# A change to a kernel

A Trainium2 kernel in Tile. Each change is traced through the code before it is run; then its result is given, and at the end why.

## The reference

~~~python
import math
import jax, jax.numpy as jnp
from jax import lax
import numpy as np
D_MODEL = 1024
BATCH = 1
SEQ = 512
DEPTH = 2
DEC_BATCH = 8
DEC_SEQ = 4
PAST_LEN = 4096
PAGE_SIZE = 128
N_RET_HEADS = 4
HD_QK = 128
HD_V = 256
D_RET_QK = N_RET_HEADS * HD_QK
D_RET_V = N_RET_HEADS * HD_V
D_CONV = 1024
CONV_W = 3
D_FF = 2816
CHUNK = 128
ROPE_BASE = 10000.0
NORM_EPS = 1e-6
N_NORMS = 6
IN_SIZES = (D_RET_QK, D_RET_QK, D_RET_V, D_RET_V, D_CONV, D_CONV, D_CONV, 2 * D_MODEL)
N_IN = sum(IN_SIZES)
kernel_name = "retention_shortconv_gated_hybrid_step"
def rmsnorm(x, g):
    xf = x.astype(jnp.float32)
    y = xf * lax.rsqrt(jnp.mean(xf * xf, axis=-1, keepdims=True) + NORM_EPS)
    return (y * g.astype(jnp.float32)).astype(x.dtype)
def head_rmsnorm(x):
    xf = x.astype(jnp.float32)
    return (xf * lax.rsqrt(jnp.mean(xf * xf, axis=-1, keepdims=True) + NORM_EPS)).astype(x.dtype)
def swiglu(x, w_up, w_down):
    gate, up = jnp.split(x @ w_up, 2, axis=-1)
    return (jax.nn.silu(gate) * up) @ w_down
def rotary(x, pos):
    d = x.shape[-1]
    half = d // 2
    inv_freq = ROPE_BASE ** (-(jnp.arange(half, dtype=jnp.float32) * 2.0 / d))
    ang = pos.astype(jnp.float32)[:, None] * inv_freq[None, :]
    cos = jnp.cos(ang)[None, :, None, :]
    sin = jnp.sin(ang)[None, :, None, :]
    xf = x.astype(jnp.float32)
    x1, x2 = xf[..., :half], xf[..., half:]
    return jnp.concatenate([x1 * cos - x2 * sin, x2 * cos + x1 * sin], axis=-1).astype(x.dtype)
def log_gammas():
    gam = 1.0 - jnp.exp(jnp.linspace(math.log(1.0 / 32), math.log(1.0 / 512), N_RET_HEADS, dtype=jnp.float32))
    return jnp.log(gam)
def retention(q, k, v, s0):
    B, T, H, _ = q.shape
    C = math.gcd(T, CHUNK)
    n = T // C
    lg = log_gammas()
    idx = jnp.arange(C, dtype=jnp.float32)
    diff = idx[:, None] - idx[None, :]
    dmat = jnp.where(diff[None] >= 0, jnp.exp(jnp.maximum(diff, 0.0)[None] * lg[:, None, None]), 0.0)
    xi = jnp.exp((idx[:, None] + 1.0) * lg[None, :])[None, :, :, None]
    zeta = jnp.exp((C - 1.0 - idx)[:, None] * lg[None, :])[None, :, :, None]
    g_chunk = jnp.exp(C * lg)[None, :, None, None]
    def to_chunks(t):
        return t.astype(jnp.float32).reshape(B, n, C, H, t.shape[-1]).transpose(1, 0, 2, 3, 4)
    def step(s, blk):
        qc, kc, vc = blk
        scores = jnp.einsum('bihd,bjhd->bhij', qc, kc) * dmat[None]
        inner = jnp.einsum('bhij,bjhe->bihe', scores, vc)
        cross = jnp.einsum('bihd,bhde->bihe', qc, s) * xi
        s_new = g_chunk * s + jnp.einsum('bjhd,bjhe->bhde', kc * zeta, vc)
        return s_new, inner + cross
    s_fin, o = lax.scan(step, s0.astype(jnp.float32), (to_chunks(q), to_chunks(k), to_chunks(v)))
    o = o.transpose(1, 0, 2, 3, 4).reshape(B, T, H, HD_V)
    return o.astype(v.dtype), s_fin.astype(s0.dtype)
def short_conv(a, buf, w):
    T = a.shape[1]
    full = jnp.concatenate([buf.astype(a.dtype), a], axis=1)
    z = sum(w[i] * full[:, i:i + T] for i in range(CONV_W))
    return z, full[:, -(CONV_W - 1):]
def mixer(u, pos, s0, buf0, w_in, conv_w, w_ret_out, w_conv_out, w_o):
    B, T, _ = u.shape
    proj = u @ w_in
    cuts = [int(c) for c in np.cumsum(IN_SIZES)[:-1]]
    q, k, v, g, bg, cg, xc, gates = jnp.split(proj, cuts, axis=-1)
    q = rotary(q.reshape(B, T, N_RET_HEADS, HD_QK), pos)
    k = rotary(k.reshape(B, T, N_RET_HEADS, HD_QK), pos) * (HD_QK ** -0.5)
    v = v.reshape(B, T, N_RET_HEADS, HD_V)
    o, s_new = retention(q, k, v, s0)
    o = head_rmsnorm(o).reshape(B, T, D_RET_V)
    o_ret = (jax.nn.silu(g) * o) @ w_ret_out
    z, buf_new = short_conv(cg * xc, buf0, conv_w)
    o_conv = (bg * z) @ w_conv_out
    gate_r, gate_c = jnp.split(jax.nn.sigmoid(gates), 2, axis=-1)
    merged = gate_r * o_ret + gate_c * o_conv
    return merged @ w_o, s_new, buf_new
def layer(x, pos, s0, buf0, norms, w_ffn1_up, w_ffn1_down, w_in, conv_w, w_ret_out, w_conv_out, w_o,
          w_ffn2_up, w_ffn2_down):
    h = x + 0.5 * rmsnorm(swiglu(rmsnorm(x, norms[0]), w_ffn1_up, w_ffn1_down), norms[1])
    m, s_new, buf_new = mixer(rmsnorm(h, norms[2]), pos, s0, buf0, w_in, conv_w, w_ret_out, w_conv_out, w_o)
    h = h + rmsnorm(m, norms[3])
    h = h + 0.5 * rmsnorm(swiglu(rmsnorm(h, norms[4]), w_ffn2_up, w_ffn2_down), norms[5])
    return h, s_new, buf_new
def setup_inputs(seed: int = 0) -> dict:
    key = jax.random.key(seed)
    ks = jax.random.split(key, 16)
    f32 = jnp.float32
    def nrm(k, shape, scale):
        return jax.random.normal(k, shape, f32) * scale
    return {
        "x_prompt": nrm(ks[0], (BATCH, SEQ, D_MODEL), 1.0),
        "x_sample": nrm(ks[1], (DEC_BATCH, DEC_SEQ, D_MODEL), 1.0),
        "state_ret": nrm(ks[2], (DEPTH, DEC_BATCH, N_RET_HEADS, HD_QK, HD_V), 1.0),
        "state_conv": nrm(ks[3], (DEPTH, DEC_BATCH, CONV_W - 1, D_CONV), 0.5),
        "norms": 1.0 + nrm(ks[4], (DEPTH, N_NORMS, D_MODEL), 0.05),
        "w_ffn1_up": nrm(ks[5], (DEPTH, D_MODEL, 2 * D_FF), D_MODEL ** -0.5),
        "w_ffn1_down": nrm(ks[6], (DEPTH, D_FF, D_MODEL), D_FF ** -0.5),
        "w_in": nrm(ks[7], (DEPTH, D_MODEL, N_IN), D_MODEL ** -0.5),
        "conv_w": nrm(ks[8], (DEPTH, CONV_W, D_CONV), CONV_W ** -0.5),
        "w_ret_out": nrm(ks[9], (DEPTH, D_RET_V, D_MODEL), D_RET_V ** -0.5),
        "w_conv_out": nrm(ks[10], (DEPTH, D_CONV, D_MODEL), D_CONV ** -0.5),
        "w_o": nrm(ks[11], (DEPTH, D_MODEL, D_MODEL), D_MODEL ** -0.5),
        "w_ffn2_up": nrm(ks[12], (DEPTH, D_MODEL, 2 * D_FF), D_MODEL ** -0.5),
        "w_ffn2_down": nrm(ks[13], (DEPTH, D_FF, D_MODEL), D_FF ** -0.5),
    }
def reference(x_prompt, x_sample, state_ret, state_conv, norms, w_ffn1_up, w_ffn1_down, w_in, conv_w,
              w_ret_out, w_conv_out, w_o, w_ffn2_up, w_ffn2_down):
    pos_p = jnp.arange(SEQ, dtype=jnp.int32)
    pos_s = PAST_LEN + jnp.arange(DEC_SEQ, dtype=jnp.int32)
    yp, ys = x_prompt, x_sample
    sp_list, bp_list, ss_list, bs_list = [], [], [], []
    for l in range(DEPTH):
        params = (norms[l], w_ffn1_up[l], w_ffn1_down[l], w_in[l], conv_w[l], w_ret_out[l], w_conv_out[l],
                  w_o[l], w_ffn2_up[l], w_ffn2_down[l])
        s0_p = jnp.zeros((BATCH, N_RET_HEADS, HD_QK, HD_V), x_prompt.dtype)
        b0_p = jnp.zeros((BATCH, CONV_W - 1, D_CONV), x_prompt.dtype)
        yp, sp, bp = layer(yp, pos_p, s0_p, b0_p, *params)
        ys, ss, bs = layer(ys, pos_s, state_ret[l], state_conv[l], *params)
        sp_list.append(sp); bp_list.append(bp); ss_list.append(ss); bs_list.append(bs)
    ret_state_prompt = jnp.stack(sp_list)
    conv_state_prompt = jnp.stack(bp_list)
    ret_state_sample = jnp.stack(ss_list)
    conv_state_sample = jnp.stack(bs_list)
    return (yp, ys, ret_state_prompt, conv_state_prompt, ret_state_sample, conv_state_sample)
_drawn_inputs = setup_inputs
def setup_inputs(seed=0):
    import zlib
    import numpy as np
    out = dict(_drawn_inputs(seed))
    spreads = {}
    factors = {}
    for name, (base, spread) in spreads.items():
        noise = np.random.default_rng([zlib.crc32(name.encode()), seed]).standard_normal(out[name].shape)
        drawn = base * np.exp(spread * noise) if base else spread * noise
        out[name] = __import__('jax').numpy.asarray(drawn.astype(out[name].dtype))
    for name, factor in factors.items():
        out[name] = (out[name] * factor).astype(out[name].dtype)
    return out
~~~

## The kernel

This version passes the check below. Parts that the changes do not touch are left out, as marked.

~~~python
import math
from contextlib import ExitStack
import numpy as np
import concourse.bass as bass
import concourse.tile as tile
from concourse import mybir
F32 = mybir.dt.float32
F32R = mybir.dt.float32r
AF = mybir.ActivationFunctionType
ALU = mybir.AluOpType
DM = 1024
SEQ = 512
# ... lines 13 to 16 left out
NT = SEQ + NS
HALF = NT // 2
# ... lines 19 to 21 left out
DV = 256
DFF = 2816
P = 128
KT = DM // P
FT = DFF // P
PARTS = [(0, 8), (8, 15), (15, 22)]
EPS = 1e-6
QK_SCALE = DQK ** -0.5
C_COS, C_SIN, C_XI, C_DM = 0, 544, 1088, 1600
C_ID, C_SEL = 2112, 2240
C_ZETA, C_ZS, C_MS, C_MB, C_NEG = 2368, 2372, 2388, 2516, 2524
C_END = 2528
I_Q, I_K, I_V, I_G, I_BG, I_CG, I_XC, I_GR, I_GC = 0, 4, 8, 16, 24, 32, 40, 48, 56
RAW_BUFS = 3
HL_BUFS = 6
LOOK = 4
U_BUFS = 47
T_BUFS = 12
TAIL = 5
# ... lines 41 to 49 stand in the diff
    gam = np.float32(1.0) - np.exp(lin.astype(np.float64)).astype(np.float32)
    return np.log(gam.astype(np.float64)).astype(np.float32)
def f32exp(x):
    return np.exp(x.astype(np.float32).astype(np.float64)).astype(np.float32)
def constant_table():
    c = np.zeros((P, C_END), np.float32)
    half = DQK // 2
    inv = np.power(np.float32(10000.0), -(np.arange(half, dtype=np.float32) * np.float32(2.0) / np.float32(DQK)))
    pos = np.concatenate([np.arange(SEQ), np.tile(PAST + np.arange(TS), NB)]).astype(np.float32)
    ang = (pos[:, None] * inv[None, :].astype(np.float32)).astype(np.float32).astype(np.float64)
    cos, sin = np.cos(ang).astype(np.float32).T, np.sin(ang).astype(np.float32).T
    c[:half, C_COS:C_COS + NT] = cos
    c[half:, C_COS:C_COS + NT] = cos
    c[:half, C_SIN:C_SIN + NT] = sin
    c[half:, C_SIN:C_SIN + NT] = -sin
    lg = log_gammas()
# ... lines 66 to 84 left out
class Job:
    def __init__(self, w, mv, evac, before=None, after=None):
        self.w, self.mv, self.evac, self.before, self.after = w, mv, evac, before, after
class Trunk:
    def __init__(self, ctx, tc, a):
# ... lines 90 to 93 left out
        self.wp = ctx.enter_context(tc.tile_pool(name="wts", bufs=1))
        self.pp = ctx.enter_context(tc.tile_pool(name="psum", bufs=1, space=bass.MemoryType.PSUM))
        self.uid = 0
        self.jobs = []
        self.n_loaded = self.n_prepped = 0
        self.raw, self.hl = {}, {}
# ... lines 100 to 106 left out
    def t(self, s, dt=F32):
        return self.tp.tile([P, HALF], dt, tag="t", name=self.name(s))
    def ps(self):
        return self.pp.tile([P, 512], F32, tag="mm", bufs=4, name=self.name("mm"))
    def misc(self):
        return self.pp.tile([P, 512], F32, tag="misc", bufs=4, name=self.name("misc"))
    def c(self, at, n, rows=P):
        return self.const[:rows, at:at + n]
    def hs(self, half):
        return slice(half * HALF, (half + 1) * HALF)
    def load(self, upto):
        while self.n_loaded < min(upto, len(self.jobs)):
            w = self.jobs[self.n_loaded].w
            n = w.shape[1]
            r = self.wp.tile([P, 1024], F32, tag="raw", bufs=RAW_BUFS, name=self.name("raw"))
            self.nc.sync.dma_start(out=r[:, :n], in_=w)
            self.raw[self.n_loaded] = (r, n)
            self.n_loaded += 1
    def prep_hi(self):
        i = self.n_prepped
        self.load(i + 1)
        r, n = self.raw.pop(i)
        hi = self.wp.tile([P, 1024], F32R, tag="whi", bufs=HL_BUFS, name=self.name("whi"))
        lo = self.wp.tile([P, 1024], F32R, tag="wlo", bufs=HL_BUFS, name=self.name("wlo"))
        self.nc.scalar.activation(out=hi[:, :n], in_=r[:, :n], func=AF.Copy)
        self.hl[i] = (hi, lo)
        self.n_prepped += 1
        def prep_lo(eng):
            eng.tensor_tensor(out=lo[:, :n], in0=r[:, :n], in1=hi[:, :n].bitcast(F32), op=ALU.subtract)
            self.load(i + 1 + RAW_BUFS)
        return prep_lo
    def prep(self, upto):
        while self.n_prepped < min(upto, len(self.jobs)):
            self.prep_hi()(self.nc.vector)
    def mm(self, ps, w, x, start, stop):
        self.nc.tensor.matmul(out=ps[:, :HALF], lhsT=w, rhs=x, start=start, stop=stop)
    def step(self, i, k, nk, mv, banks):
        hi, lo = self.hl[i]
        ks = slice(k * P, (k + 1) * P)
        xh, xl = mv
        for half, ps in banks:
            self.mm(ps, hi[:, ks], xh[:, self.hs(half)], k == 0, False)
            self.mm(ps, hi[:, ks], xl[:, self.hs(half)], False, False)
        for half, ps in banks:
            self.mm(ps, lo[:, ks], xh[:, self.hs(half)], False, k == nk - 1)
        self.clock += 3 * len(banks) * 0.1157
    def run(self, i):
        j = self.jobs[i]
        self.prep(i + 1 + LOOK)
        if j.before:
            j.before()
        mv = j.mv()
        banks = [(0, self.ps()), (1, self.ps())]
        for k, m in enumerate(mv):
            self.step(i, k, len(mv), m, banks)
            self.tick()
        for half, ps in banks:
            self.evac(j, half, ps)
        if j.after:
            j.after()
    def evac(self, j, half, ps):
        rest = j.evac(half, ps)
        if rest:
            rest()
    def tick(self, drain=False):
        while self.side and (drain or self.clock - self.side_at >= self.side[0][0]):
            self.side.pop(0)[1]()
    def square_sum(self, acc, half, src, f, later=None):
        nc = self.nc
        if f == 0:
            nc.scalar.activation(out=acc[:, self.hs(half)], in_=src, func=AF.Square)
# ... lines 178 to 180 left out
        a = acc[:, self.hs(half)]
        if f < KT - 1:
            nc.gpsimd.tensor_tensor(out=a, in0=a, in1=q, op=ALU.add)
            return
        def last():
            nc.vector.scalar_tensor_tensor(out=a, in0=q, scalar=EPS * DM / P, in1=a, op0=ALU.add, op1=ALU.add)
        if later is None:
            last()
        else:
            later.append(last)
    def urgent(self):
        return self.tc.high_priority(offset=URGENT)
    def rstd(self, acc, half, out, d):
        nc = self.nc
        ps = self.misc()
        nc.tensor.matmul(out=ps[:, :HALF], lhsT=self.ones, rhs=acc[:, self.hs(half)], start=True, stop=True)
        self.clock += 0.457
        y, q = self.t("y0"), self.t("yq")
        with self.urgent():
            nc.scalar.activation(out=y, in_=ps[:, :HALF], func=AF.Abs_reciprocal_sqrt, scale=1.0 / d)
            nc.scalar.activation(out=q, in_=y, func=AF.Square)
            nc.vector.scalar_tensor_tensor(out=q, in0=ps[:, :HALF], scalar=-0.5 / d, in1=q, op0=ALU.mult, op1=ALU.mult)
            nc.vector.scalar_tensor_tensor(out=out[:, self.hs(half)], in0=q, scalar=1.5, in1=y, op0=ALU.add, op1=ALU.mult)
    def split(self, hi, lo, x, sl):
        self.nc.scalar.activation(out=hi[:, sl], in_=x[:, sl], func=AF.Copy)
        self.nc.vector.tensor_tensor(out=lo[:, sl], in0=x[:, sl], in1=hi[:, sl].bitcast(F32), op=ALU.subtract)
    def gain(self, l, n, f):
        return self.par[:, (l * 6 + n) * KT + f:(l * 6 + n) * KT + f + 1]
    def ffn_jobs(self, ph):
# ... lines 210 to 212 left out
        jobs = []
        ph["y"] = {}
        for pi, (p0, p1) in enumerate(PARTS):
            hh = {}
            def pair(i, hh=hh):
                st = {}
                def mv():
                    return list(zip(ph["xh"], ph["xl"]))
                def ev_gate(half, ps):
                    g = st[half] = self.t("sg")
                    nc.vector.tensor_tensor(out=g, in0=ps[:, :HALF], in1=ph["r"][:, self.hs(half)], op=ALU.mult)
                    return lambda: nc.scalar.activation(out=g, in_=g, func=AF.Silu)
                def ev_up(half, ps):
                    if half == 0:
                        hh[i] = (self.u("hh", F32R), self.u("hl", F32R))
                    s = self.hs(half)
                    t = self.t("tu")
                    nc.vector.tensor_tensor(out=t, in0=ps[:, :HALF], in1=ph["r"][:, s], op=ALU.mult)
                    hi, lo = hh[i]
                    def rest():
                        nc.vector.tensor_tensor(out=t, in0=t, in1=st[half], op=ALU.mult)
                        nc.scalar.activation(out=hi[:, s], in_=t, func=AF.Copy)
                        nc.vector.tensor_tensor(out=lo[:, s], in0=t, in1=hi[:, s].bitcast(F32), op=ALU.subtract)
                    return rest
                return [Job(up[l, n, i], mv, ev_gate), Job(up[l, n, FT + i], mv, ev_up)]
            for i in range(p0, p1):
                jobs += pair(i)
            def dn(m, pi=pi, p0=p0, p1=p1, hh=hh):
                last = pi == len(PARTS) - 1
                def mv():
                    return [hh[i] for i in range(p0, p1)]
                def ev(half, ps):
                    s = self.hs(half)
                    if pi == 0:
                        if half == 0:
                            ph["y"][m] = self.u("y")
                        nc.scalar.activation(out=ph["y"][m][:, s], in_=ps[:, :HALF], func=AF.Copy)
                    else:
                        y = ph["y"][m][:, s]
                        nc.vector.tensor_tensor(out=y, in0=ps[:, :HALF], in1=y, op=ALU.add)
                        if last:
                            self.y_stats(ph, m, half)
                return Job(down[l, n, m, :, p0 * P:p1 * P], mv, ev)
            jobs += [dn(m) for m in range(KT)]
        return jobs
    def y_stats(self, ph, m, half):
        if m == 0 and half == 0:
            ph["yacc"] = self.u("yacc")
        later = ph.setdefault("last", []) if half else None
        self.square_sum(ph["yacc"], half, ph["y"][m][:, self.hs(half)], m, later)
    def mix_jobs(self, ph):
# ... lines 264 to 266 left out
        jobs = []
# ... lines 268 to 270 left out
        def mv():
            return list(zip(ph["xh"], ph["xl"]))
        def rot(half, ps, dst, s):
# ... lines 274 to 277 left out
            nc.vector.scalar_tensor_tensor(out=d, in0=ps[:, :HALF], scalar=s, in1=cr[:, sl], op0=ALU.mult, op1=ALU.mult)
            for o, i in ((slice(64, 128), slice(0, 64)), (slice(0, 64), slice(64, 128))):
                nc.vector.scalar_tensor_tensor(out=t[o, :], in0=ps[i, :HALF], scalar=s, in1=sr[i, sl],
                                               op0=ALU.mult, op1=ALU.mult)
            nc.vector.tensor_tensor(out=d, in0=d, in1=t, op=ALU.add)
        def head(h):
# ... lines 284 to 292 left out
            def ev_v(e):
                def ev(half, ps):
                    if half == 0:
                        st["v"][e] = self.u("v")
                    s = self.hs(half)
                    nc.vector.tensor_tensor(out=st["v"][e][:, s], in0=ps[:, :HALF], in1=ph["r"][:, s], op=ALU.mult)
                return ev
            def ev_g(e):
                def ev(half, ps):
                    if half == 0:
                        st["sg"][e] = self.u("sg")
                    s = self.hs(half)
                    g = st["sg"][e][:, s]
                    nc.vector.tensor_tensor(out=g, in0=ps[:, :HALF], in1=ph["r"][:, s], op=ALU.mult)
                    nc.scalar.activation(out=g, in_=g, func=AF.Silu)
                return ev
# ... lines 309 to 311 left out
            return [Job(w[l, I_Q + h], mv, ev_q), Job(w[l, I_K + h], mv, ev_k),
                    Job(w[l, I_V + 2 * h], mv, ev_v(0)), Job(w[l, I_V + 2 * h + 1], mv, ev_v(1)),
                    Job(w[l, I_G + 2 * h], mv, ev_g(0)), Job(w[l, I_G + 2 * h + 1], mv, ev_g(1), after=go)]
        def conv(f):
            st = {}
            def ev_cg(half, ps):
                t = st[half] = self.t("cg")
                nc.vector.tensor_tensor(out=t, in0=ps[:, :HALF], in1=ph["r2"][:, self.hs(half)], op=ALU.mult)
            def ev_xc(half, ps):
                if half == 0:
                    A = st["A"] = self.u("A")
                    S = st["S"] = self.tp.tile([P, NB, 6], F32, tag="as", bufs=2, name=self.name("as"))
                    nc.gpsimd.memset(A[:, 0:2], 0.0)
                    nc.gpsimd.tensor_copy(S[:, :, 0:2], ph["sc"][:, f])
                A, S = st["A"], st["S"]
                t = st[half]
                n = HALF if half == 0 else SEQ - HALF
                nc.vector.tensor_tensor(out=A[:, 2 + half * HALF:2 + half * HALF + n], in0=ps[:, :n], in1=t[:, :n],
                                        op=ALU.mult)
                if half == 1:
                    nc.vector.tensor_tensor(out=S[:, :, 2:6], in0=ps[:, n:HALF].rearrange("p (b j) -> p b j", j=TS),
                                            in1=t[:, n:HALF].rearrange("p (b j) -> p b j", j=TS), op=ALU.mult)
                    z = st["z"] = self.u("z")
                    zs = z[:, SEQ:NT].rearrange("p (b j) -> p b j", j=TS)
                    cw = [self.cw[:, (l * 3 + i) * KT + f:(l * 3 + i) * KT + f + 1] for i in range(3)]
                    nc.scalar.activation(out=z[:, :SEQ], in_=A[:, 0:SEQ], func=AF.Copy, scale=cw[0])
                    nc.scalar.activation(out=zs, in_=S[:, :, 0:4], func=AF.Copy, scale=cw[0])
                    for i in (1, 2):
                        nc.vector.scalar_tensor_tensor(out=z[:, :SEQ], in0=A[:, i:i + SEQ], scalar=cw[i],
# ... lines 341 to 343 left out
                    nc.gpsimd.tensor_copy(ph["cs"][:, f, 0:2], A[:, SEQ:SEQ + 2])
                    nc.gpsimd.tensor_copy(ph["cs"][:, f, 2:18].rearrange("p (b j) -> p b j", j=2), S[:, :, 4:6])
            def ev_bg(half, ps):
                s = self.hs(half)
                t = self.t("bg")
                nc.vector.tensor_tensor(out=t, in0=ps[:, :HALF], in1=ph["r"][:, s], op=ALU.mult)
# ... lines 350 to 354 left out
            return [Job(w[l, I_CG + f], mv, ev_cg), Job(w[l, I_XC + f], mv, ev_xc), Job(w[l, I_BG + f], mv, ev_bg)]
        def split_bz(f):
            bzhl[f] = (self.u("bh", F32R), self.u("bl", F32R))
            self.split(*bzhl[f], bz.pop(f), slice(0, NT))
        def split_ret(f):
            rhl[f] = (self.u("rh", F32R), self.u("rl", F32R))
            self.split(*rhl[f], ret.pop(f), slice(0, NT))
        def out_pair(m, wi, wo, hl, last):
            st = {}
            def ev_gate(half, ps):
# ... lines 365 to 368 left out
                nc.vector.tensor_tensor(out=g, in0=ps[:, :HALF], in1=ph["r"][:, s], op=ALU.mult)
                nc.scalar.activation(out=g, in_=g, func=AF.Sigmoid)
            def ev_out(half, ps):
                s = self.hs(half)
                g = st["g"][:, s]
                nc.vector.tensor_tensor(out=g, in0=ps[:, :HALF], in1=g, op=ALU.mult)
                if not last:
                    rm[m] = st["g"]
                    return
                if half == 0 and (m < 3 or m == KT - 1):
# ... lines 379 to 384 left out
            return [Job(w[l, wi + m], mv, ev_gate), Job(wo[l, m], lambda: [hl[f] for f in range(KT)], ev_out)]
# ... lines 386 to 388 left out
        def ready_ret():
            self.tick(drain=True)
            for f in range(KT):
# ... lines 392 to 395 left out
        def ready_merged():
            for m in range(3, KT - 1):
                mhl[m] = (self.u("mh", F32R), self.u("ml", F32R))
                self.split(*mhl[m], rm.pop(m), slice(0, NT))
        def wo(m):
            def ev(half, ps):
                if half == 0:
                    ph["y"][m] = self.u("y")
                nc.scalar.activation(out=ph["y"][m][:, self.hs(half)], in_=ps[:, :HALF], func=AF.Copy)
                self.y_stats(ph, m, half)
            return Job(a["w_o"][l, m], lambda: [mhl[f] for f in range(KT)], ev)
        def out_states():
            nc.gpsimd.dma_start(out=a["conv_out"][l], in_=ph["cs"])
        for h in range(NH):
            jobs += head(h)
        first = len(jobs)
        for f in range(3):
            jobs += conv(f)
        jobs[first].before = square_r
        first = len(jobs)
        for m in range(KT):
            jobs += out_pair(m, I_GR, a["w_ret_out"], rhl, False)
        jobs[first].before = ready_ret
        first = len(jobs)
        for f in range(3, KT):
            jobs += conv(f)
        jobs[first].before = ready_conv
        jobs[-1].after = out_states
        for m in range(KT):
            jobs += out_pair(m, I_GC, a["w_conv_out"], bzhl, True)
        jobs[-1].before = ready_merged
        jobs += [wo(m) for m in range(KT)]
        return jobs
    def mix_start(self, ph):
        nc, l = self.nc, ph["l"]
        ph["cosr"], ph["sinr"] = self.u("cosr"), self.u("sinr")
        ph["sc"] = self.tp.tile([P, KT, NB, 2], F32, tag="sc", bufs=1, name=self.name("sc"))
        ph["cs"] = self.tp.tile([P, KT, 18], F32, tag="cs", bufs=1, name=self.name("cs"))
        nc.gpsimd.dma_start(out=ph["sc"], in_=self.a["state_conv"][l])
    def mix_tables(self, ph, half):
        nc, s = self.nc, self.hs(half)
        r = ph["r"][:, s]
        nc.vector.tensor_tensor(out=ph["cosr"][:, s], in0=r, in1=self.c(C_COS, NT)[:, s], op=ALU.mult)
        nc.vector.tensor_tensor(out=ph["sinr"][:, s], in0=r, in1=self.c(C_SIN, NT)[:, s], op=ALU.mult)
    def retention(self, ph, st):
# ... lines 441 to 446 left out
        S = slice(SEQ, NT)
# ... lines 448 to 450 left out
        def every_b(at):
            return self.c(at, TS).unsqueeze(1).to_broadcast([P, NB, TS])
# ... lines 453 to 458 left out
        nc.vector.tensor_tensor(out=k4[:, :, 1], in0=kb, in1=k4[:, :, 0].bitcast(F32), op=ALU.subtract)
        for e in range(2):
# ... lines 461 to 463 left out
            nc.vector.tensor_tensor(out=v4[:, 1], in0=vb, in1=v4[:, 0].bitcast(F32), op=ALU.subtract)
# ... lines 465 to 470 left out
        nc.vector.tensor_tensor(out=qm[:, :, NS:NS + TS], in0=bj(qx), in1=qm[:, :, 0:TS].bitcast(F32), op=ALU.subtract)
# ... lines 472 to 474 left out
        def split_state(g):
            hi, lo = d["hl", g] = self.u("s0h", F32R, [P, 2, DV]), self.u("s0l", F32R, [P, 2, DV])
            nc.scalar.activation(out=hi, in_=d["s0", g], func=AF.Copy)
            nc.vector.tensor_tensor(out=lo, in0=d["s0", g], in1=hi.bitcast(F32), op=ALU.subtract)
        load_state(0)
        load_state(1)
        def s_transposes():
            ps = self.misc()
# ... lines 483 to 487 left out
            nc.scalar.activation(out=d["v4"][:, 0:DV], in_=ps[:, P:3 * P], func=AF.Copy)
            nc.scalar.activation(out=d["kps"][:, 0:P], in_=ps[:, 0:P], func=AF.Copy)
# ... lines 490 to 494 left out
        def s_scores():
            ps = self.misc()
# ... lines 497 to 506 left out
        def s_group(g):
            px, py = self.misc(), self.misc()
            hi, lo = d.pop(("hl", g))
            n = 0
            for b in range(2):
                lhsT = self.qm[:, (2 * g + b) * P:(2 * g + b + 1) * P]
                for x in (hi, lo):
# ... lines 514 to 522 left out
            if g == 0:
                nc.scalar.activation(out=oc, in_=px[:64, :DV], func=AF.Copy)
            else:
                nc.vector.tensor_tensor(out=oc, in0=px[:64, :DV], in1=oc, op=ALU.add)
            s0 = d.pop(("s0", g))
# ... lines 528 to 536 left out
        def p_tk():
            ps = self.misc()
# ... lines 539 to 542 left out
            nc.scalar.activation(out=d["kn"][:, :SEQ], in_=ps, func=AF.Copy, scale=self.c(C_ZETA + h, 1))
        def p_tv(i):
            ps = self.misc()
            for c in range(2):
                for e in range(2):
                    at = (2 * i + c) * P
                    nc.tensor.transpose(ps[:, (2 * c + e) * P:(2 * c + e + 1) * P], v[e][:, at:at + P], ident)
            self.clock += 0.44
            d["vn", i] = self.u("vn")
            nc.scalar.activation(out=d["vn", i][:, :SEQ], in_=ps, func=AF.Copy)
        def p_scores():
            ps = self.misc()
            for c in range(4):
                cs = slice(c * P, (c + 1) * P)
# ... lines 557 to 566 left out
        def vn(c, e0, e1):
            at = (c % 2) * DV
            return d["vn", c // 2][:, at + e0:at + e1]
        def state(c):
            return d["S", (c - 1) // 2][:, ((c - 1) % 2) * DV:((c - 1) % 2 + 1) * DV]
        def p_states(i):
            ps = self.misc()
# ... lines 574 to 587 left out
        def p_out(e):
            ps = self.misc()
            for c in range(4):
                cs = slice(c * P, (c + 1) * P)
# ... lines 592 to 598 left out
            nc.scalar.activation(out=d["o", e][:, :SEQ], in_=ps, func=AF.Copy)
        def s_out():
            ps = self.misc()
# ... lines 602 to 605 left out
            d["acc"] = self.u("hacc")
            q1 = self.u("hsq")
            for e in range(2):
                nc.scalar.activation(out=d["o", e][:, S], in_=ps[:, e * P:e * P + NS], func=AF.Copy)
            nc.scalar.activation(out=d["acc"], in_=d["o", 0], func=AF.Square)
            nc.scalar.activation(out=q1, in_=d["o", 1], func=AF.Square)
            nc.vector.scalar_tensor_tensor(out=d["acc"], in0=q1, scalar=EPS * DV / P, in1=d["acc"],
                                           op0=ALU.add, op1=ALU.add)
            for e in range(2):
                nc.gpsimd.tensor_tensor(out=sg[e], in0=d["o", e], in1=sg[e], op=ALU.mult)
        def h_norm():
            rh = self.u("rh")
            for half in range(2):
                self.rstd(d["acc"], half, rh, DV)
            for e in range(2):
                nc.vector.tensor_tensor(out=sg[e], in0=sg[e], in1=rh, op=ALU.mult)
                ph["ret"][2 * h + e] = sg[e]
            d.clear()
        self.side_at = self.clock
        self.side += [(1.5, s_transposes), (3.0, p_tk), (4.5, s_scores), (6.0, lambda: p_tv(0)), (7.5, lambda: s_group(0)),
                      (9.0, lambda: p_tv(1)), (11.5, lambda: s_group(1)), (13.0, p_scores), (15.5, lambda: s_group(2)),
                      (17.0, lambda: p_states(0)), (19.5, lambda: s_group(3)), (21.0, lambda: p_states(1)),
                      (24.0, lambda: p_out(0)), (26.5, lambda: p_out(1)), (29.0, s_out), (34.0, h_norm)]
    def run_part(self, i, half, mid=None, at=0, ps=None):
        mv = self.jobs[i].mv()
        ps = self.ps() if ps is None else ps
        for k, m in enumerate(mv):
            self.step(i, k, len(mv), m, [(half, ps)])
            if mid and k == at:
                mid()
        return ps
    def gpost(self, ph, f):
        at = (ph["l"] * 3 + ph["pre"] // 2) * KT + f
        return self.gp[:, at:at + 1]
    def pre_tiles(self, nxt):
        nxt["acc"], nxt["r"] = self.u("acc"), self.u("r")
        nxt["xh"] = [self.u("xh", F32R) for _ in range(KT)]
        nxt["xl"] = [self.u("xl", F32R) for _ in range(KT)]
    def pre_hi(self, nxt, f, half):
        s = self.hs(half)
        self.nc.scalar.activation(out=nxt["xh"][f][:, s], in_=self.x[:, f, s], func=AF.Copy,
                                  scale=self.gain(nxt["l"], nxt["pre"], f))
    def pre_lo(self, nxt, f, half):
        s = self.hs(half)
        self.nc.vector.scalar_tensor_tensor(
            out=nxt["xl"][f][:, s], in0=self.x[:, f, s], scalar=self.gain(nxt["l"], nxt["pre"], f),
            in1=nxt["xh"][f][:, s].bitcast(F32), op0=ALU.mult, op1=ALU.subtract)
    def pre_sum(self, nxt, f, half):
        self.square_sum(nxt["acc"], half, self.x[:, f, self.hs(half)], f)
    def chain(self, ev, at, ph, nxt, half):
        nc, s = self.nc, self.hs(half)
        ts = {}
        def scale(f):
            t = ts[f] = self.t("yg")
            nc.vector.scalar_tensor_tensor(out=t, in0=ph["y"][f][:, s], scalar=self.gpost(ph, f), in1=ph["ry"][:, s],
                                           op0=ALU.mult, op1=ALU.mult)
        def add(f):
            x = self.x[:, f, s]
            nc.vector.tensor_tensor(out=x, in0=x, in1=ts.pop(f), op=ALU.add)
            if nxt is None:
                nc.sync.dma_start(out=self.a["y"][f, :, s], in_=x)
        for f in range(KT):
            t = at + STEP * f
            ev(t, lambda f=f: scale(f))
            ev(t + STEP + 0.4, lambda f=f: add(f))
# ... lines 671 to 677 stand in the diff
        def step(k):
            for n in range(3):
                self.step(i0 + n, k, KT, (nxt["xh"][k], nxt["xl"][k]), [(half, banks[n])])
        def part(n):
            banks.append(self.run_part(i0 + n, half, ps=self.misc() if n == 4 else None))
        for k in range(KT):
            ev(at + k * d / KT * 3, lambda k=k: step(k))
        for n in range(3, HEAD):
            ev(at + n * d, lambda n=n: part(n))
        return banks
    def boundary(self, ph, nxt, i):
        nc, script = self.nc, []
        def ev(t, fn):
# ... lines 691 to 720 stand in the diff
            self.head_rest(nxt, i + TAIL)
    def play(self, script):
        E = mybir.EngineType
        with self.tc.manual_schedule(engines={E.DVE, E.Activation, E.Pool}):
            for _, _, fn in sorted(script, key=lambda e: e[:2]):
                fn()
    def later_prep(self, ev, hi, lo, eng):
        d = []
        ev(hi, lambda: d.append(self.prep_hi()))
        ev(lo, lambda: d[0](eng))
    def head_script(self, ev, nxt, i0):
        nc = self.nc
# ... lines 733 to 763 stand in the diff
        hl = self.hl
        for n in range(3):
            hl[n] = (self.wp.tile([P, 1024], F32R, tag="whi", bufs=HL_BUFS, name=self.name("whi")),
# ... lines 767 to 801 stand in the diff
        nc.sync.dma_start(out=self.cw, in_=a["conv_w"])
        for l in range(DEPTH):
            for n, s in ((0, 0.5), (1, 1.0), (2, 0.5)):
                src = self.par[:, (l * 6 + 2 * n + 1) * KT:(l * 6 + 2 * n + 2) * KT]
                nc.vector.tensor_scalar(out=self.gp[:, (l * 3 + n) * KT:(l * 3 + n + 1) * KT], in0=src, scalar1=s,
                                        scalar2=None, op0=ALU.mult)
    def trunk(self):
        nc, a = self.nc, self.a
        lg = log_gammas()
        self.g_chunk = f32exp(np.float32(P) * lg)
        self.g_sample = f32exp(np.float32(TS) * lg)
        self.const = self.cp.tile([P, C_END], F32, tag="ct", name="ct")
        self.par = self.cp.tile([P, DEPTH * 6 * KT], F32, tag="par", name="par")
        self.cw = self.cp.tile([P, DEPTH * 3 * KT], F32, tag="cw", name="cw")
        self.gp = self.cp.tile([P, DEPTH * 3 * KT], F32, tag="gp", name="gp")
        self.qm = self.cp.tile([P, NB * (P + TS)], F32R, tag="qm", name="qm")
        self.l1 = self.cp.tile([P, P], F32R, tag="l1", name="l1")
        self.x = self.cp.tile([P, KT, NT], F32, tag="x", name="x")
# ... lines 820 to 824 left out
        for l in range(DEPTH):
            phases += [dict(kind="ffn", l=l, n=0, pre=0), dict(kind="mix", l=l, pre=2), dict(kind="ffn", l=l, n=1, pre=4)]
        for ph in phases:
            starts.append(len(self.jobs))
            self.jobs += self.mix_jobs(ph) if ph["kind"] == "mix" else self.ffn_jobs(ph)
        starts.append(len(self.jobs))
        self.begin(phases[0])
        for n, ph in enumerate(phases):
            i1 = starts[n + 1]
            for i in range(starts[n] + HEAD, i1 - TAIL):
                self.run(i)
            self.boundary(ph, phases[n + 1] if n + 1 < len(phases) else None, i1 - TAIL)
# ... lines 837 to 846 left out
def kernel(**inputs):
# ... lines 848 to 850 left out
    x = np.concatenate([i["x_prompt"].reshape(SEQ, DM), i["x_sample"].reshape(NS, DM)], 0)
    arrays = {
        "x": np.ascontiguousarray(x.T).reshape(KT, P, NT),
        "state_ret": np.ascontiguousarray(i["state_ret"]),
        "state_conv": np.ascontiguousarray(
            i["state_conv"].reshape(DEPTH, NB, 2, KT, P).transpose(0, 4, 3, 1, 2)),
        "norms": np.ascontiguousarray(i["norms"].reshape(DEPTH * 6 * KT, P).T),
        "conv_w": np.ascontiguousarray(i["conv_w"].reshape(DEPTH * 3 * KT, P).T),
# ... lines 859 to 866 left out
    outs = {
        "y": (KT, P, NT),
        "ret_p": (DEPTH, NH, DQK, DV),
        "ret_s": (DEPTH, NB, NH, DQK, DV),
        "conv_out": (DEPTH, P, KT, 18),
    }
    nc = bacc.Bacc("TRN2", target_bir_lowering=False, num_devices=1)
    dram = {n: nc.dram_tensor("in_" + n, v.shape, F32, kind="ExternalInput").ap() for n, v in arrays.items()}
    for n, s in outs.items():
        dram[n] = nc.dram_tensor("out_" + n, s, F32, kind="ExternalOutput").ap()
# ... lines 877 to 879 left out
    y = np.ascontiguousarray(got["y"].reshape(DM, NT).T)
    cs = got["conv_out"].transpose(0, 3, 2, 1).reshape(DEPTH, 18, DM)
    return (
        y[:SEQ].reshape(1, SEQ, DM),
        y[SEQ:].reshape(NB, TS, DM),
        got["ret_p"].reshape(DEPTH, 1, NH, DQK, DV),
        np.ascontiguousarray(cs[:, :2]).reshape(DEPTH, 1, 2, DM),
        got["ret_s"],
        np.ascontiguousarray(cs[:, 2:]).reshape(DEPTH, NB, 2, DM),
    )
~~~

## The check

Each version is built for the chip and then run in the instruction-level simulator with its race detector on. The run must end, and the outputs must be finite and agree with the reference within bounds. A version can fail by a data race, a semaphore race, a deadlock, NaN or inf, wrong values, a read of memory that it has not written, or a refusal by the build. The simulator fills memory that was never written with NaN and refuses most reads of bytes that still belong to an earlier tile. Tile gives a tile its slot at its first write; tiles of one tag take their slots in the order in which the code first writes them, while other ready work may be reordered; a deadlock over slots is found when the kernel is built.

## Change 1, to the kernel above

~~~diff
--- before.py
+++ after.py
@@ -41,9 +41,11 @@
 HEAD = 5
 MM = 0.1157
 STEP = 1.2
-CHAIN_A = 3.8
-ONES_B = 1.7
+CHAIN_A = 3.2
+LAST_B = 1.2
+ONES_B = 3.3
 CHAIN_B = 3.9
+SUM_LAG = 3.0
 URGENT = 300
 def log_gammas():
     lin = np.linspace(math.log(1.0 / 32), math.log(1.0 / 512), NH, dtype=np.float32)
@@ -671,7 +673,7 @@
             if nxt is not None:
                 ev(t + STEP + 0.8, lambda f=f: self.pre_hi(nxt, f, half))
                 ev(t + 2 * STEP + 0.8, lambda f=f: self.pre_lo(nxt, f, half))
-                ev(t + STEP + 1.2, lambda f=f: self.pre_sum(nxt, f, half))
+                ev(t + STEP + (1.2 if half else SUM_LAG), lambda f=f: self.pre_sum(nxt, f, half))
     def head_part(self, ev, at, nxt, i0, half):
         banks = [self.ps() for _ in range(3)]
         d = KT * 3 * MM
@@ -691,30 +693,30 @@
             script.append((t, len(script), fn))
         mvs = [self.jobs[i + n].mv() for n in range(TAIL)]
         d = len(mvs[0]) * 3 * MM
+        tb = -d * TAIL
         banks = {}
         self.prep(i + HL_BUFS)
         self.tc.keep_in_program_order(nc.scalar.preload_act_table(AF.Abs_reciprocal_sqrt))
         ph["ry"] = self.u("ry")
         def part(n, half):
-            banks[n, half] = self.run_part(i + n, half)
+            mid = (lambda: self.rstd(ph["yacc"], 0, ph["ry"], DM)) if half == 1 and n == 0 else None
+            banks[n, half] = self.run_part(i + n, half, mid, 4)
         for half in range(2):
             at = -d * TAIL * (2 - half)
             for n in range(TAIL):
                 ev(at + d * n, lambda n=n, half=half: part(n, half))
                 ev(at + d * (n + 1) + 0.1, lambda n=n, half=half: self.evac(self.jobs[i + n], half, banks[n, half]))
-        tb = -d * TAIL
-        ev(tb + 0.5, lambda: self.rstd(ph["yacc"], 0, ph["ry"], DM))
         if nxt is not None:
             self.pre_tiles(nxt)
         self.chain(ev, tb + CHAIN_A, ph, nxt, 0)
-        ev(1.0, lambda: ph["last"].pop()())
+        ev(LAST_B, lambda: ph["last"].pop()())
         ev(ONES_B, lambda: self.rstd(ph["yacc"], 1, ph["ry"], DM))
         self.chain(ev, CHAIN_B, ph, nxt, 1)
         if nxt is not None:
+            V, G = nc.vector, nc.gpsimd
             self.head_script(ev, nxt, i + TAIL)
-            for n, (hi, lo, eng) in enumerate(((tb + d + 0.9, tb + d + 1.9, nc.gpsimd),
-                                               (tb + 2 * d + 0.9, tb + 2 * d + 1.9, nc.gpsimd),
-                                               (tb + 3 * d + 2, 3.0, nc.vector), (tb + 4 * d + 2, 7.0, nc.vector))):
+            for hi, lo, eng in ((tb + d + 0.9, tb + d + 1.9, G), (tb + 2 * d + 0.9, tb + 2 * d + 1.9, G),
+                                (tb + 3 * d + 2, 3.0, V), (tb + 4 * d + 2, 7.0, V), (6.0, 7.0, G), (20.0, 21.0, G)):
                 self.later_prep(ev, hi, lo, eng)
         self.play(script)
         if nxt is not None:
@@ -733,31 +735,38 @@
         d = KT * 3 * MM
         if nxt["kind"] == "mix":
             self.mix_start(nxt)
-        nxt["b0"] = self.head_part(ev, 0.0, nxt, i0, 0)
-        nxt["out"] = []
-        def copy(n):
-            t = self.t("out")
-            nc.scalar.activation(out=t, in_=nxt["b0"][n][:, :HALF], func=AF.Copy)
-            nxt["out"].append(t)
-        for n in range(3):
-            ev(3 * d + 0.1 + 0.3 * n, lambda n=n: copy(n))
+        banks, out = [], [{}, {}]
+        banks.append(self.head_part(ev, 0.0, nxt, i0, 0))
+        def copy(n, half):
+            t = out[half][n] = self.t("out")
+            nc.scalar.activation(out=t, in_=banks[half][n][:, :HALF], func=AF.Copy)
+        todo = []
+        def rest(half):
+            first = (3, 4) if nxt["kind"] == "mix" else ()
+            for n in (*first, *(n for n in range(HEAD) if n not in first)):
+                if n == 0 and first:
+                    self.mix_tables(nxt, half)
+                todo.append(self.jobs[i0 + n].evac(half, out[half].get(n, banks[half][n])))
+            if half == 1:
+                for fn in todo:
+                    if fn:
+                        fn()
         ev(3 * d + 0.5, lambda: self.rstd(nxt["acc"], 0, nxt["r"], DM))
-        nxt["b1"] = self.head_part(ev, HEAD * d, nxt, i0, 1)
-        ev(HEAD * d + 3 * d + 0.5, lambda: self.rstd(nxt["acc"], 1, nxt["r"], DM))
-        def first_half():
-            if nxt["kind"] == "mix":
-                self.mix_tables(nxt, 0)
-            for n in range(HEAD):
-                self.evac(self.jobs[i0 + n], 0, nxt["out"][n] if n < 3 else nxt["b0"][n])
-        ev(HEAD * d + 2.5, first_half)
+        banks.append(self.head_part(ev, HEAD * d, nxt, i0, 1))
+        ev((HEAD + 3) * d + 0.5, lambda: self.rstd(nxt["acc"], 1, nxt["r"], DM))
+        for half in range(2):
+            for n in range(3):
+                ev((HEAD * half + 3) * d + 0.1 + 0.3 * n, lambda n=n, half=half: copy(n, half))
+        ev(HEAD * d + 2.5, lambda: rest(0))
+        nxt["rest"] = lambda: rest(1)
     def head_rest(self, nxt, i0):
-        self.prep(i0 + HEAD + 2)
-        if nxt["kind"] == "mix":
-            self.mix_tables(nxt, 1)
-        for n in range(HEAD):
-            self.evac(self.jobs[i0 + n], 1, nxt["b1"][n])
+        nxt["rest"]()
     def begin(self, ph):
         nc, a = self.nc, self.a
+        script = []
+        def ev(t, fn):
+            script.append((t, len(script), fn))
+        nc.scalar.preload_act_table(AF.Abs_reciprocal_sqrt)
         nc.sync.dma_start(out=self.par, in_=a["norms"])
         xin = a["x"].rearrange("f p t -> p f t")
         raw = [self.wp.tile([P, 1024], F32, tag="raw", bufs=RAW_BUFS, name=self.name("raw")) for _ in range(3)]
@@ -767,35 +776,56 @@
                      self.wp.tile([P, 1024], F32R, tag="wlo", bufs=HL_BUFS, name=self.name("wlo")))
         self.pre_tiles(ph)
         A, B = self.hs(0), self.hs(1)
-        for g in range(2):
-            fs, ks = slice(4 * g, 4 * g + 4), slice(512 * g, 512 * g + 512)
-            nc.sync.dma_start(out=self.x[:, fs, A], in_=xin[:, fs, A])
-            for n in range(3):
-                nc.sync.dma_start(out=raw[n][:, ks], in_=self.jobs[n].w[:, ks])
-        for g in range(2):
-            fs = slice(4 * g, 4 * g + 4)
-            nc.sync.dma_start(out=self.x[:, fs, B], in_=xin[:, fs, B])
+        def load_x(f0, f1, s):
+            nc.sync.dma_start(out=self.x[:, f0:f1, s], in_=xin[:, f0:f1, s])
+        def load_w(n, g):
+            nc.sync.dma_start(out=raw[n][:, 512 * g:512 * g + 512], in_=self.jobs[n].w[:, 512 * g:512 * g + 512])
+        load_x(0, 2, A)
+        for n in range(3):
+            load_w(n, 0)
+        load_x(2, 4, A)
+        load_x(4, 8, A)
+        for n in range(3):
+            load_w(n, 1)
+        load_x(0, 4, B)
         self.n_loaded = self.n_prepped = 3
-        for g in range(2):
+        def w_hi(n, g):
             ks = slice(512 * g, 512 * g + 512)
+            nc.scalar.activation(out=hl[n][0][:, ks], in_=raw[n][:, ks], func=AF.Copy)
+        def w_lo(n, g):
+            ks = slice(512 * g, 512 * g + 512)
+            nc.vector.tensor_tensor(out=hl[n][1][:, ks], in0=raw[n][:, ks], in1=hl[n][0][:, ks].bitcast(F32),
+                                    op=ALU.subtract)
+        def x(f, half):
+            self.pre_hi(ph, f, half)
+            self.pre_lo(ph, f, half)
+        def w(n, g):
+            w_hi(n, g)
+            w_lo(n, g)
+        t = -9.0
+        for fn in (lambda: x(0, 0), lambda: w(0, 0), lambda: w(1, 0), lambda: w(2, 0), lambda: x(1, 0), lambda: x(2, 0),
+                   lambda: x(3, 0), lambda: x(4, 0), lambda: w(0, 1), lambda: w(1, 1), lambda: w(2, 1),
+                   lambda: x(5, 0), lambda: x(6, 0), lambda: x(7, 0)):
+            ev(t, fn)
+            t += 0.1
+        def more():
+            self.load(5)
+            load_x(4, 8, B)
+            self.load(6)
             for n in range(4):
-                self.pre_hi(ph, 4 * g + n, 0)
-                self.pre_lo(ph, 4 * g + n, 0)
-                if n < 3:
-                    hi, lo = hl[n]
-                    nc.scalar.activation(out=hi[:, ks], in_=raw[n][:, ks], func=AF.Copy)
-                    nc.vector.tensor_tensor(out=lo[:, ks], in0=raw[n][:, ks], in1=hi[:, ks].bitcast(F32), op=ALU.subtract)
-        self.load(6)
-        for f in range(KT):
-            self.pre_sum(ph, f, 0)
-        for f in range(KT):
-            self.pre_hi(ph, f, 1)
-            self.pre_lo(ph, f, 1)
-        self.prep(5)
-        for f in range(KT):
-            self.pre_sum(ph, f, 1)
-        script = []
-        self.head_script(lambda t, fn: script.append((t, len(script), fn)), ph, 0)
+                x(n, 1)
+            for f in range(KT):
+                self.pre_sum(ph, f, 0)
+            self.prep(5)
+            for n in range(4, 8):
+                x(n, 1)
+            for f in range(KT):
+                self.pre_sum(ph, f, 1)
+        ev(-1.0, more)
+        self.head_script(ev, ph, 0)
+        V, G = nc.vector, nc.gpsimd
+        for hi, lo, eng in ((18.0, 19.0, V), (20.0, 21.0, G)):
+            self.later_prep(ev, hi, lo, eng)
         self.play(script)
         self.head_rest(ph, 0)
         nc.sync.dma_start(out=self.const, in_=a["consts"])
~~~

### Trace

1. The hunks, in order.
   - Constants: `CHAIN_A` 3.8 to 3.2, `ONES_B` 1.7 to 3.3, new `LAST_B` 1.2 and `SUM_LAG` 3.0. They are only event times.
   - `chain`: `pre_sum` of half 0 moves later; it touches `nxt["acc"]`.
   - `boundary`: the `rstd` of `yacc` half 0 leaves its own event and becomes `mid` of `run_part(i + 0, 1)`, called at k = 4. It uses one misc bank and two "t" tiles and writes `ph["ry"]` half 0. Two later preps are added (tags raw, whi, wlo).
   - `head_script`: half 1 is also copied out of PSUM into "t" tiles. The evacuations go through `rest(half)`, whose second parts wait in `todo` until half 1.
   - `head_rest` now only calls `nxt["rest"]`.
   - `begin`: a table preload, regrouped loads of x and weights, the preparation moved into the script, and two later preps.

2. How script time becomes program order. `play` runs `for _, _, fn in sorted(script, key=lambda e: e[:2])`, so events trace in order of time, then of insertion. Dependencies follow access history in trace order. A read traced before a write therefore gets the earlier bytes, and the later write waits behind it.

3. Boundary times for a feed-forward phase. The last part has 22 - 15 = 7 moving pairs, so d = 7 * 3 * 0.1157 = 2.43 and tb = -12.15. For half 0, `at = -d * TAIL * (2 - half)` is -24.3, and for half 1 it is -12.15.
   - First trip, half 0, n = 0: part at -24.3, evacuation at -21.77.
   - Middle trip, n = 2: part at -19.44, evacuation at -16.91.
   - Last trip, n = 4: part at -14.58, evacuation at `at + d * 5 + 0.1` = -12.05, which is tb + 0.1.
   - Half 1, n = 0: part at tb = -12.15.

   So `part(0, 1)` is traced before the evacuation of job i + 4, half 0.

4. Is the statistic complete when `mid` reads it? Inside `part(0, 1)`, `run_part` runs `self.step(...)` and then `if mid and k == at: mid()` with at = 4. There are 7 trips (8 for `wo`), so k = 4 is reached. `mid` is `self.rstd(ph["yacc"], 0, ph["ry"], DM)`, whose matmul has `rhs=acc[:, self.hs(half)]`.

   The writers of `yacc` half 0 are the evacuations of m = 0 to 7. Job i + 4 is m = 7, since the phase ends with KT = 8 such jobs and TAIL is 5. Its `ev` adds into y, then calls `y_stats`, then `square_sum` with f = 7. There `later` is None for half 0, so `last()` runs at once and adds the eighth square and `EPS * DM / P`. All of this is traced at tb + 0.1, after the whole of `part(0, 1)`, including its `mid`.

5. Does any line put the sum first? The removed line was `ev(tb + 0.5, lambda: self.rstd(ph["yacc"], 0, ph["ry"], DM))`, which came after tb + 0.1. The position k = 4 inside `run_part` places the matmul later in PE time, but one Python call traces all 7 trips without playing other events in between. No printed line evacuates job 4, half 0 earlier. For `wo`, d = 8 * 3 * 0.1157 = 2.78 and the order is the same: tb, then tb + 0.1.

   The read thus sees seven of the eight squares. These bytes are written and finite, and the late add is ordered behind the read, so this is neither a race nor a read of unwritten memory.

6. The effect. `rstd` divides by d = 1024 a sum over 896 rows. The scale in `ry` half 0 is too large by about sqrt(8/7) = 1.069. `scale(f)` multiplies every y[f] of half 0 by it, and `add` puts the result into x. This happens in all six phases, for columns 0 to 271 of 544. A 7 % error in each normalized branch goes into y, and through later phases into the states, in a kernel that splits the operands of its `step` matmuls into high and low parts for fp32-like accuracy.

7. Could an earlier failure hide this, such as a deadlock over whi? There are six slots. At the boundary, `prep(i + HL_BUFS)` fills i to i + 5. The later preps are head jobs 1 to 6. The last, at 20.0, is written into the slot of head job 0, whose last step is traced at 13.88 + 7 * 1.04 = 21.17. ACT then waits for that PE work. The step needs `xl` of f = 7, half 1, traced at 3.9 + 8.4 + 3.2 = 15.5, and banks already held, so nothing waits in a cycle. `begin` has the same pattern at 20.0, with its half-1 inputs made in `more` at -1.0.

8. "t" slots (12). For a feed-forward head, `rest(0)` leaves sg, tu, sg, tu, sg alive: five. Half 1 adds three copies (eight) and `rstd` two more (ten), which are freed again. `rest(1)` adds five while the copies are released one by one, peaking near ten. Chain tiles have ended by then. The count stays under 12.

9. Deferred closures. `ev_up` binds `t`, `s`, `hi`, `lo` and `half` per call. `todo` runs each gate job's closure before that of its up job, so Silu on `st[half]` precedes its multiply. `hh` is set in half 0 and first written in `todo`. The names and bytes agree.

10. The mm banks. Half 0 of the head takes three plus one. Copies near 8.4 to 9.0 release three, half 1 starts at 13.88, and its part 3 at 22.2 follows `rest(0)` at 16.4, which reads half 0's bank 3. Four slots suffice.

11. `begin` and the chain. Every x and raw piece has its DMA traced before its reader: `load_x(4, 8, B)` precedes `x(n, 1)` for n = 4 to 7. In the chain, `SUM_LAG` puts the last `pre_sum` of half 0 at tb + 3.2 + 8.4 + 4.2, at most 3.65, before the `rstd` at 8.83. `LAST_B` at 1.2 follows the evacuation at 0.1 and precedes `ONES_B`. All are ordered.

12. Weighing. The single fault found is certain on every schedule, because trace order fixes it: the norm of half 0 is taken without the last block of 128 rows. No deadlock, unwritten read or refusal appears in the printed lines before it. The run should end with finite outputs about 7 % off in the normalized branches, so wrong values are forecast.

Verdict before the run: it gives wrong values (chance of passing: 4 in 100).

### Result

The version gave wrong values.

~~~text
output 0 (1, 512, 1024): relative error 6.810e-02 (under 2e-2 is asked for); farthest at (0, 75, 84): -6.327826976776123 for -5.489048004150391
output 1 (8, 4, 1024): relative error 1.927e-05 (under 2e-2 is asked for); farthest at (1, 0, 734): 0.5474569201469421 for 0.547660231590271
output 2 (2, 1, 4, 128, 256): relative error 2.560e-02 (under 2e-2 is asked for); farthest at (1, 0, 3, 116, 38): -3.277283191680908 for -3.0467159748077393
output 3 (2, 1, 2, 1024): relative error 2.954e-03 (under 2e-2 is asked for); farthest at (1, 0, 1, 403): 2.4769744873046875 for 2.498115062713623
output 4 (2, 8, 4, 128, 256): relative error 6.164e-06 (under 2e-2 is asked for); farthest at (0, 0, 3, 66, 169): 0.2915910482406616 for 0.29183822870254517
output 5 (2, 8, 2, 1024): relative error 1.367e-05 (under 2e-2 is asked for); farthest at (1, 0, 0, 640): 0.4959370791912079 for 0.4960865080356598
~~~

## Trying a fix

Steps 4 and 5 found this fault: `mid` reads `yacc` before event tb + 0.1. The 6.810e-02 of output 0, farthest at token 75 in columns 0 to 271, matches the 1.069 of step 6; output 1, all in half 1, is sound. The evacuation must precede `part(0, 1)`.

~~~diff
--- before.py
+++ after.py
@@ -706,5 +706,5 @@
             for n in range(TAIL):
                 ev(at + d * n, lambda n=n, half=half: part(n, half))
-                ev(at + d * (n + 1) + 0.1, lambda n=n, half=half: self.evac(self.jobs[i + n], half, banks[n, half]))
+                ev(at + d * (n + 1) - 0.1, lambda n=n, half=half: self.evac(self.jobs[i + n], half, banks[n, half]))
         if nxt is not None:
             self.pre_tiles(nxt)
~~~

The evacuation of job i + 4, half 0, now stands at tb - 0.1, so the eighth square and the epsilon are added before `mid` reads the sum at k = 4. Every other evacuation still follows its own part, and half 1 still ends before `LAST_B`. Banks are released no later in trace order. Moving 0.2 may swap a few chain events on other tiles. The failing run ended without a deadlock and half 1 was right, so little else should hide. Chance of passing: 94 in 100.

The patched version passed the check.

The run confirms that tracing the evacuation first closes the fault; the patched version was not run on a chip. The patch is a cure and keeps the whole change. It moves all ten evacuations by 0.2, though only job i + 4, half 0, needed it. "may swap a few chain events" is too narrow: evacuations also pass the next `part`, and the last passes the head's first `step(0)`. "half 1 was right" is too wide as well: the sample columns came out clean, but the prompt columns of half 1 take state from earlier tokens through the retention, and output 3, taken from tokens 510 and 511, was off by 2.954e-03, within the bound. Calling that `rstd` from an event after tb + 0.1 and before tb + `CHAIN_A` should also mend it.

## Why change 1 failed

The deciding rule comes from the code: `play` fixes trace order by event time through `sorted(script, key=lambda e: e[:2])`, and dependencies follow that order, so a late add waits behind the read. The kernel before the change was protected by `ev(tb + 0.5, ...)`, an event of its own. The built program itself holds the wrong order, so a chip would be harmed too; that was not run.

The trace in hindsight. The forecast was right. Steps 4 and 5 decided it, and both hold. Recounted, d = 7 * 3 * 0.1157 = 2.43, tb = -12.15, sqrt(8/7) = 1.069, and the head times 13.88, 21.17 and 8.83 all hold. The run ending with finite outputs supports steps 7 to 11, which found no deadlock over slots and no unwritten read. The clean sample outputs support the ordering of half 1, and the pass of the patched version shows no second fault behind the first. Steps 8 and 9 rest on the printed feed-forward evacuations; the Q and K evacuations and their rotary body are partly left out.

To carry over. When an event in a time-sorted script is turned into a callback inside another event, compare the enclosing event's time, not the callback's place in its loop, with the last write of what the callback reads.
